# A change to a kernel

A Trainium2 kernel in Tile. Each change is traced through the code before it is run; then its result is given, and at the end why.

## The inputs

From the reference program:

~~~python
D_MODEL = 1024
BATCH = 1
SEQ = 512
DEPTH = 2
CHUNK = 64
RET_HEADS = 4
RET_DK = 128
RET_DV = 256
CA_HEADS = 8
CA_DH = 64
CA_LEFT_CHUNKS = 8
REL_CLIP = 256
DA_HEADS = 4
DA_DH = 64
Q_BLOCK = 128
FFN_HIDDEN = -(-8 * D_MODEL // (3 * 256)) * 256
ROPE_THETA = 10000.0
LN_EPS = 1e-5
NEG_INF = -1e30
DEEPNORM_ALPHA = (2.0 * DEPTH) ** 0.25
DEEPNORM_BETA = (8.0 * DEPTH) ** -0.25
N_BRANCHES = 3
RET_QK_W = RET_HEADS * RET_DK
RET_V_W = RET_HEADS * RET_DV
CA_W = CA_HEADS * CA_DH
DA_QK_W = 2 * DA_HEADS * DA_DH
DA_V_W = DA_HEADS * 2 * DA_DH
IN_WIDTHS = (RET_QK_W, RET_QK_W, RET_V_W, RET_V_W, CA_W, CA_W, CA_W, DA_QK_W, DA_QK_W, DA_V_W, N_BRANCHES * D_MODEL)
IN_IS_VALUE = (False, False, True, False, False, False, True, False, False, True, False)
IN_TOTAL = sum(IN_WIDTHS)
kernel_name = "hybrid_retention_chunkattn_diffattn_deepnorm"
~~~

The reference program's inputs, by name, type and shape:

~~~text
x: float32 [1, 512, 1024]
w_in: float32 [2, 1024, 9216]
ret_norm_g: float32 [2, 256]
ca_rel_bias: float32 [2, 8, 513]
da_lambda_q1: float32 [2, 64]
da_lambda_k1: float32 [2, 64]
da_lambda_q2: float32 [2, 64]
da_lambda_k2: float32 [2, 64]
da_norm_g: float32 [2, 128]
w_branch_a: float32 [2, 1024, 1024]
w_branch_b: float32 [2, 512, 1024]
w_branch_c: float32 [2, 512, 1024]
b_merge: float32 [2, 3072]
w_out: float32 [2, 1024, 1024]
ln1_g: float32 [2, 1024]
ln1_b: float32 [2, 1024]
w_ffn_in: float32 [2, 1024, 5632]
w_ffn_out: float32 [2, 2816, 1024]
ln2_g: float32 [2, 1024]
ln2_b: float32 [2, 1024]
~~~

## The kernel

This version passes the check below. Parts that the changes do not touch are left out, as marked.

~~~python
import functools
import math
from contextlib import ExitStack
import numpy as np
import concourse.bass as bass
import concourse.tile as tile
from concourse import mybir
from concourse._compat import with_exitstack
from concourse.masks import make_identity
F32 = mybir.dt.float32
F32R = mybir.dt.float32r
AF = mybir.ActivationFunctionType
ALU = mybir.AluOpType
P = 128
S = 512
D = 1024
NT = S // P
KT = D // P
DEPTH = 2
CHUNK = 64
RET_HEADS, RET_DK, RET_DV = 4, 128, 256
CA_HEADS, CA_DH = 8, 64
DA_HEADS, DA_DH = 4, 64
REL_CLIP = 256
FFN = 2816
FT = FFN // P
LN_EPS = 1e-5
NEG = -1e30
ALPHA = (2.0 * DEPTH) ** 0.25
ROPE_THETA = 10000.0
RQ, RK, RV, RG, CQ, CK, CV, DQ, DK, DV, GATE = (
    0, 512, 1024, 2048, 3072, 3584, 4096, 4608, 5120, 5632, 6144)
PACK = {0: (0, 0), 1: (1, 0), 3: (1, 384), 2: (2, 0)}
PACKW = [512, 512, 256]
EARLY = [(0, 0), (0, 1), (0, 2), (0, 3), (2, 0), (2, 1)]
NSLOT = 61
AHEAD = 3
NSTAGE = 4
GROUPS = [(0, 4), (8, 4)]
REST = 16
@with_exitstack
def trunk(ctx, tc, x_in, xT_in, w_in, ret_norm_g, da_norm_g, lq1, lk1, lq2, lk2, w_a, w_b, w_c, b_merge, w_out,
          ln1_g, ln1_b, w_ffn_in, w_ffn_out, ln2_g, ln2_b, rel, rope_ret, rope_da, decay, out):
    nc = tc.nc
    ctx.enter_context(nc.allow_low_precision("float32 operands are carried exactly as pairs of float32r"))
    cpool = ctx.enter_context(tc.tile_pool(name="cpool", bufs=1))
    small = ctx.enter_context(tc.tile_pool(name="small", bufs=6))
    gp = ctx.enter_context(tc.tile_pool(name="gp", bufs=NSLOT))
    wst = ctx.enter_context(tc.tile_pool(name="wst", bufs=NSTAGE))
    wsp = ctx.enter_context(tc.tile_pool(name="wsp", bufs=AHEAD))
    psp = ctx.enter_context(tc.tile_pool(name="psp", bufs=8, space=bass.MemoryType.PSUM))
    dram = ctx.enter_context(tc.tile_pool(name="dram", bufs=1, space=bass.MemoryType.DRAM))
    ident = cpool.tile([P, P], F32, name="ident")
    make_identity(nc, ident)
    saved = [dram.tile([S, D], F32, name=f"saved{i}") for i in range(2 * DEPTH - 1)]
# ... lines 56 to 59 left out
        return gp.tile([P, 512], dt, tag="g", name=name)
    def f(ap):
        return ap.bitcast(F32)
    def bank(name="ps"):
        return psp.tile([P, 512], F32, tag="ps", name=name)
    class Pair:
        def __init__(self, name="pr"):
            self.hi = g(F32R, name + "h")
            self.lo = g(F32R, name + "l")
# ... lines 69 to 72 left out
    def triangle(name):
        return [Pair(name), Pair(name), HalfPair(name)]
    def part_hi(hi, src, scale=None):
        if scale is None:
            nc.scalar.copy(hi, src)
        else:
            nc.scalar.activation(hi, src, AF.Copy if isinstance(scale, float) else AF.Identity, scale=scale)
    def part_lo(lo, src, hi, scale=None):
        if scale is None:
            nc.vector.tensor_sub(lo, src, f(hi))
        else:
            nc.vector.scalar_tensor_tensor(lo, src, scale, f(hi), op0=ALU.mult, op1=ALU.subtract)
    def split(pr, src, cols=slice(None), scale=None):
        part_hi(pr.hi[:, cols], src, scale)
        part_lo(pr.lo[:, cols], src, pr.hi[:, cols], scale)
    def mm3(ps, lh, ll, rh, rl, start, stop, onto=False):
        nc.tensor.matmul(ps, lh, rh, start=start, stop=False, skip_group_check=onto)
        nc.tensor.matmul(ps, lh, rl, start=False, stop=False, skip_group_check=onto)
        nc.tensor.matmul(ps, ll, rh, start=False, stop=stop, skip_group_check=onto)
    class Wt:
        def __init__(self, pieces, nk, later=False):
            ncol = sum(ap.shape[1] for ap in pieces)
            n = nk * ncol
            st = wst.tile([P, 2048], F32, tag="st", name="st")[:, :n].rearrange("p (k c) -> p k c", k=nk)
            hi = wsp.tile([P, 2048], F32R, tag="wh", name="wh")[:, :n]
# ... lines 98 to 105 left out
            for a in range(0, nk, h):
                self.split(a, min(a + h, nk))
# ... lines 108 to 113 left out
        def split(self, a, b):
            return [nc.scalar.copy(self.hi[:, a:b], self.st[:, a:b]),
                    nc.vector.tensor_sub(self.lo[:, a:b], self.st[:, a:b], f(self.hi[:, a:b]))]
    class Halves:
# ... lines 118 to 123 left out
            t = wst.tile([P, 2048], F32, tag="st", name="st")[:, :512 * self.kh]
# ... lines 125 to 127 left out
        def more(self, t, i, j):
            nc.gpsimd.dma_start(t, self.src(i, j), accum_op=ALU.add)
        def block(self, t):
            return Staged(t, self.kh)
# ... lines 132 to 134 left out
        def g(self):
            return self.block(self.__dict__.pop("c"))
    class Chain(Halves):
        def take(self, i, j):
            b = self.block(self.a)
            self.more(self.a, i, j)
            return b
        def m1(self):
# ... lines 143 to 148 left out
        def m2(self):
            return self.block(self.load(1, 0))
        def v(self):
            return self.block(self.load(1, 1))
        def h(self):
            return self.block(self.__dict__.pop("a"))
    class Close(Halves):
# ... lines 156 to 158 left out
        def m1(self):
            return self.block(self.load(0, 0))
        def v(self):
            self.d = self.load(1, 1)
            b = self.block(self.d)
            nc.vector.tensor_add(self.d, self.d, self.__dict__.pop("a"))
            return b
        def m2(self):
            self.e = self.load(1, 0)
            b = self.block(self.e)
            nc.vector.tensor_add(self.e, self.e, self.d)
            return b
        def y(self):
            return self.block(self.a)
        def x(self):
            return self.block(self.__dict__.pop("d"))
        def h(self):
            return self.block(self.__dict__.pop("e"))
# ... lines 177 to 180 left out
            self.hi = wsp.tile([P, 2048], F32R, tag="wh", name="wh")[:, :n].rearrange("p (k c) -> p k c", k=nk)
# ... lines 182 to 184 left out
    class Quarters:
        A, B = slice(0, 256), slice(256, 512)
        def __init__(self, p1=None, p2=None):
            self.use = {}
            if p1 is not None:
                self.put("m1", p1, self.A)
                self.put("m2", p2, self.A)
# ... lines 192 to 194 left out
        def sums(self, t1, t2, scale=None):
# ... lines 196 to 201 left out
            p12, p43 = Pair("s12"), Pair("s43")
            split(p12, sa, scale=scale)
            split(p43, sb, scale=scale)
            for name, pr, sl in (("y", p12, a), ("x", p12, b), ("v", p43, a), ("g", p43, b)):
                self.put(name, pr, sl)
    class Twins:
# ... lines 208 to 210 left out
        def put(self, name, pr):
            for i, q in enumerate(self.each):
                q.put(name, pr, slice(256 * i, 256 * i + 256))
        def part(self, name, src):
            pr = Pair("q" + name)
            split(pr, src)
            self.put(name, pr)
        def ready(self, a12):
            self.a12 = a12
            self.part("m1", self.a11)
            self.part("m2", a12)
# ... lines 222 to 235 left out
    def product(acts, name, j, wt, ps=None):
        onto, sl = ps is not None, slice(P * j, P * j + P)
        ps = ps if onto else bank("pf")
        for k in range(wt.nk):
            hi, lo = acts[k].use[name]
            mm3(ps, hi[:, sl], lo[:, sl], wt.hi[:, k], wt.lo[:, k], k == 0 and not onto, k == wt.nk - 1, onto)
        return ps
    def proj_T(act, wt, c0, nk=KT, ps=None, half=None):
        ps = bank("pt") if ps is None else ps
        sl = slice(0, S) if half is None else slice(256 * half, 256 * half + 256)
        for k in range(nk):
            a = act[k]
            mm3(ps[:, sl], wt.hi[:, k, c0:c0 + P], wt.lo[:, k, c0:c0 + P], a.hi[:, sl], a.lo[:, sl],
                k == 0, k == nk - 1)
        return ps
    def proj_T_half0(act, jobs, hooks):
        for k in range(KT):
# ... lines 253 to 255 left out
            for wt, c0, ps in jobs:
                mm3(ps[:, :256], wt.hi[:, k, c0:c0 + P], wt.lo[:, k, c0:c0 + P], a.hi[:, :256], a.lo[:, :256],
                    k == 0, k == KT - 1)
    def proj_N(act, wts, t, ps, k0=0, start=True, stop=True):
        sl = slice(P * t, P * t + P)
        rows = [(wt, k) for wt in wts for k in range(wt.nk)]
        for i, (wt, k) in enumerate(rows):
            a = act[k0 + i]
            mm3(ps, a.hi[:, sl], a.lo[:, sl], wt.hi[:, k], wt.lo[:, k], start and i == 0, stop and i == len(rows) - 1)
# ... lines 265 to 277 left out
    class QK:
        def __init__(self):
            self.q = [g(F32R, "qs") for _ in range(2)]
            self.k = [g(F32R, "ks") for _ in range(2)]
            self.kl = [g(F32R, "kl") for _ in range(2)]
            nc.gpsimd.memset(f(self.kl[0][B]), 0.0)
            nc.gpsimd.memset(f(self.kl[1][A]), 0.0)
        def set_q(self, src, scale):
            for q, own, oth in ((self.q[0], A, B), (self.q[1], B, A)):
                part_hi(q[own], src[own], scale)
                part_lo(q[oth], src[own], q[own], scale)
# ... lines 289 to 297 left out
    def softmax_num(qk, j, tb, E):
        sums = small.tile([P, NT], F32, tag="sums", name="sums")
        mx = small.tile([P, NT], F32, tag="mx", name="mx")
        for nt in range(NT - 1, -1, -1):
            w = P * (nt + 1)
            pk, c = PACK[NT - 1 - nt]
            ps = bank("psc")
# ... lines 305 to 307 left out
            nc.vector.tensor_tensor_reduce(out=e, in0=ps[:, :w], in1=tb[:, 0:w][:, ::-1], op0=ALU.add,
                                           op1=ALU.min, scale=1.0, scalar=3e38, accum_out=m)
            nc.scalar.activation(e, e, AF.Exp, bias=m, scale=-1.0, accum_out=sums[:, nt:nt + 1])
        return sums
    def transpose_triangle(E, pr):
        for b in range(3):
            ps = bank("ptr")
            for mt in range(NT):
# ... lines 316 to 318 left out
                for nt in range(mt, NT):
                    pk, c = PACK[NT - 1 - nt]
# ... lines 321 to 323 left out
            split(pr[b], ps[:, :w], cols=slice(0, w))
    def load_rows(dst, src):
        for hf in range(2):
            nc.sync.dma_start(dst[hf], src[:, 512 * hf:512 * hf + 512])
    def bcast_rows(src):
        r = [g(name="bc") for _ in range(2)]
        for hf in range(2):
            nc.sync.dma_start(r[hf], src[:, 512 * hf:512 * hf + 512].to_broadcast([P, 512]))
        return r
    class Norm:
        def __init__(self, z, gcol, bcol, gam, bet, xT, dst, rows=None):
            self.__dict__.update(z=z, gcol=gcol, bcol=bcol, gam=gam, bet=bet, xT=xT, dst=dst, rows=rows)
            self.st = [small.tile([P, 2, 6], F32, tag="bn", name="bn") for _ in range(NT)]
            self.banks = {}
        def stats(self, t, hf):
            nc.vector.bn_stats(self.st[t][:, hf], self.z[t][hf])
        def finish(self, t):
# ... lines 341 to 347 left out
            for hf, (z, bet) in enumerate(zip(self.z[t], self.bet)):
                nc.vector.scalar_tensor_tensor(z, z, rs[:, 0:1], bet, op0=ALU.mult, op1=ALU.add)
# ... lines 350 to 358 left out
        def transposes(self, t):
            hf, j = divmod(t, 2)
            if j == 0:
                self.banks[hf] = [bank("px") for _ in range(4)]
            for k in range(KT):
                ps = self.banks[hf][k // 2]
                o = 256 * (k % 2) + P * j
                nc.tensor.transpose(ps[:, o:o + P], self.z[t][k // 4][:, P * (k % 4):P * (k % 4) + P], ident)
        def transposes_of(self, hf, b):
            ps = bank("px")
            self.banks[hf] = {b: ps}
# ... lines 370 to 375 left out
        def to_T(self, hf, ks=range(KT)):
            cols = slice(256 * hf, 256 * hf + 256)
            for k in ks:
                if self.xT[k] is None:
                    self.xT[k] = Pair("xT")
                src = self.banks[hf][k // 2][:, 256 * (k % 2):256 * (k % 2) + 256]
# ... lines 382 to 387 left out
                nc.scalar.activation(t, src, AF.Identity, scale=self.gcol[:, k:k + 1], bias=self.bcol[:, k:k + 1])
                split(self.xT[k], t, cols=cols)
# ... lines 390 to 396 left out
    def item(specs, fn, *groups):
        items.append((specs, fn, groups))
    pending = []
    def between():
        if pending:
            for fn in pending.pop(0):
                fn()
    def run_items():
        ready, at = [], 0
        def fetch():
            nonlocal at
            specs, at = items[at][0], at + 1
            ready.append([])
            if at == 1:
                ready[-1] += first_blocks(*specs)
                return
            for sp in specs:
                ready[-1].append(sp() if callable(sp) else Wt(*sp))
        for i, (specs, fn, groups) in enumerate(items):
# ... lines 416 to 419 left out
            while pending:
                between()
    warm = bank("warm")
    for _ in range(16):
        nc.tensor.transpose(warm[:, :P], ident, ident)
    def first_blocks(*specs):
        wts = [Wt(*sp, later=True) for sp in specs]
        for k in range(0, KT, 2):
            for i, wt in enumerate(wts[:2]):
                wt.load(k, k + 2)
                xfs[0][k + i] = g(name="xf")
                nc.sync.dma_start(xfs[0][k + i], xT_in[P * (k + i):P * (k + i) + P])
        wts[2].load(0, KT)
        for k in range(0, KT, 2):
            for i, wt in enumerate(wts[:2]):
                src, pr = xfs[0][k + i], Pair("xT")
                xTs[0][k + i] = pr
                for ins in wt.split(k, k + 2):
# ... lines 438 to 440 left out
        for k in range(0, KT, KT // 2):
            for ins in wts[2].split(k, k + KT // 2):
                tc.keep_in_program_order(ins)
        return wts
    xTs = [[None] * KT for _ in range(DEPTH + 1)]
    xfs = [{} for _ in range(DEPTH + 1)]
    hooks = {}
    def layer(l):
        lambda_init = 0.8 - 0.6 * math.exp(-0.3 * l)
        xT, xf, xq = xTs[l], xfs[l], {}
# ... lines 451 to 459 left out
        def vectors():
# ... lines 461 to 463 left out
            for name, ap in (("bm", b_merge), ("rg", ret_norm_g), ("dg", da_norm_g), ("g1", ln1_g), ("b1", ln1_b),
                             ("g2", ln2_g), ("b2", ln2_b)):
# ... lines 466 to 509 left out
            def fn(wt):
                for j in range(2):
                    rqk_done(dst, 2 * hp + j, proj_T(xT, wt, P * j))
                    between()
            return [([wcols(base + 256 * hp, 256)], KT)], fn
        def u_first():
# ... lines 516 to 522 left out
            def whole(*wts):
                ret_tables()
                banks = [[bank("pt") for _ in range(2)] for _ in range(2)]
# ... lines 526 to 530 left out
                for i, w in enumerate(wts):
                    if i == 2:
                        vectors()
                    for j in range(2):
                        done(i, j, proj_T(xT, w, P * j) if i == 2 else banks[i][j])
            def halves(*wts):
                ret_tables()
                banks = [[bank("pt") for _ in range(2)] for _ in wts[:2]]
                proj_T_half0(xT, [(w, P * j, p[j]) for w, p in zip(wts, banks) for j in range(2)], {})
                banks.append([bank("pt") for _ in range(2)])
                proj_T_half0(xT, [(wts[2], P * j, banks[2][j]) for j in range(2)],
                             {2 * b: functools.partial(hooks[l], b) for b in range(4)})
                vectors()
                for i, (w, p) in enumerate(zip(wts, banks)):
# ... lines 545 to 549 left out
            def fn():
                xq[k].sums(xf.pop(k), xf.pop(k + 4))
            return fn
        def u_two(hv, acts, left_done, right_done):
            t, onto = {}, {"x": "m1", "g": "m1", "h": "m1", "v": "y"}
            def it(name, use):
                def fn(wt):
                    for j in range(2):
                        t[name, j] = ps = product(acts, name, j, wt, t.pop((onto.get(name), j), None))
                        if name in ("x", "g"):
                            t["m1", j] = ps
                        use(j, ps)
                        between()
# ... lines 563 to 568 left out
            def m2(j, ps):
# ... lines 570 to 582 left out
            use = {"m1": copy("c11"), "m2": m2, "y": copy("c22"), "v": copy("c12"), "x": x, "g": gg, "h": h}
            return {"c": hv.ahead_c, "a": getattr(hv, "ahead_a", None), **{k: it(k, fn) for k, fn in use.items()}}
        def rv_done(hp, t, c):
            rv[hp, t] = Pair("rv")
            split(rv[hp, t], c)
        def rg_done(hp, t, c):
            s = g(name="rg")
            nc.scalar.activation(s, c, AF.Tanh, scale=0.5)
            nc.vector.scalar_tensor_tensor(s, s, 1.0, c, op0=ALU.add, op1=ALU.mult)
# ... lines 592 to 594 left out
            def fn():
                dhs[h] = g(name="dh")
                nc.sync.dma_start(dhs[h], decay[h])
            return fn
        def s_r1(h):
            def fn():
                dh = dhs.pop(h)
                rp[h] = triangle("rp")
                q, k = rq.pop(h), rk.pop(h)
                for b in range(3):
                    tmp = g(name="rtmp")
                    for mt in range(NT):
                        if PACK[mt][0] != b:
                            continue
                        o, w = PACK[mt][1], S - P * mt
                        ps = bank("psr")
                        msl = slice(P * mt, P * mt + P)
                        mm3(ps[:, :w], k.hi[:, msl], k.lo[:, msl], q.hi[:, P * mt:], q.lo[:, P * mt:], True, True)
                        nc.vector.tensor_mul(tmp[:, o:o + w], ps[:, :w], dh[:, :w])
                    w = PACKW[b]
                    split(rp[h][b], tmp[:, :w], cols=slice(0, w))
            return fn
        def s_r2(h):
            def fn():
                pT = rp.pop(h)
                hp, hc = h // 2, slice(256 * (h % 2), 256 * (h % 2) + 256)
                ss = small.tile([P, NT], F32, tag="ss", name="ss")
                banks = []
                for t2 in range(2):
                    ps = bank("pro")
                    banks.append(ps)
# ... lines 626 to 637 left out
                rs = small.tile([P, NT], F32, tag="rsr", name="rsr")
                nc.vector.tensor_scalar(ss, ss, 4.0 / RET_DV, 4.0 * LN_EPS, op0=ALU.mult, op1=ALU.add)
                nc.gpsimd.tensor_tensor(rs, ss, mhalf, op=ALU.pow)
                os_ = []
                for t2 in range(2):
                    o = g(name="ro")
                    for j in range(2):
                        sl = slice(256 * j, 256 * j + 256)
                        nc.vector.scalar_tensor_tensor(o[:, sl], banks[t2][:, sl], rs[:, 2 * t2 + j:2 * t2 + j + 1],
# ... lines 647 to 651 left out
        def s_r3(h):
            def fn():
                os_ = rps.pop(h)
                for d in range(2):
                    ps = bank("prt")
                    for nt in range(NT):
                        nc.tensor.transpose(ps[:, P * nt:P * nt + P],
                                            os_[nt // 2][:, 256 * (nt % 2) + P * d:256 * (nt % 2) + P * d + P], ident)
                    oa[2 * h + d] = Pair("oa")
                    split(oa[2 * h + d], ps, scale=v["rg"][:, d:d + 1])
            return fn
        def v_away(dst, wd):
            def done(t, c):
                for hf in range(2):
# ... lines 666 to 670 left out
                    dst[t, hf] = dram.tile([P, 512], F32, name=f"v{l}_{wd}_{t}_{hf}")
# ... lines 672 to 674 left out
            def fn():
                for k, away in list(dst.items()):
                    dst[k] = g(F32R, "vhl")
                    nc.sync.dma_start(f(dst[k]), away)
# ... lines 679 to 684 left out
        def u_cqk(p):
            def fn(wt):
                cqk[p] = QK()
                cqk[p].set_q(proj_T(xT, wt, 0), -CA_DH ** -0.5)
                between()
                cqk[p].set_k(proj_T(xT, wt, P))
# ... lines 691 to 696 left out
        def s_c1(h):
            def fn():
                if h == 0:
                    bias_table(0)
                if h + 1 < CA_HEADS:
                    bias_table(h + 1)
                tb = ctb.pop(h)
                nc.vector.memset(tb[0:64, 0:64], -NEG)
                E = [g(name="cE") for _ in range(3)]
                sums = softmax_num(cqk[h // 2], h % 2, tb, E)
                r = small.tile([P, NT], F32, tag="rec", name="rec")
                nc.vector.reciprocal(r, sums)
                for nt in range(NT):
                    pk, c = PACK[NT - 1 - nt]
                    e = E[pk][:, c:c + P * (nt + 1)]
                    nc.vector.tensor_scalar_mul(e, e, r[:, nt:nt + 1])
                cE[h] = E
            return fn
        def s_c2(h):
            def fn():
                cP[h] = triangle("cP")
                transpose_triangle(cE.pop(h), cP[h])
            return fn
        def s_c3(h):
            def fn():
# ... lines 722 to 726 left out
                ps = bank("pco")
                for mt in range(NT):
# ... lines 729 to 733 left out
                    for x in ((hi, lo) if mt == 0 else (lo, hi)):
                        nc.tensor.matmul(*x, start=mt == 0 and x is hi, stop=mt == NT - 1 and x is hi)
# ... lines 736 to 738 left out
                if j:
                    ob[p] = Pair("ob")
                    split(ob[p], o_)
# ... lines 742 to 744 left out
        def u_dqk(h):
            def fn(wt):
                if "cd" not in tabs:
                    tabs["cd"], tabs["sd"], tabs["mask"] = g(name="cosd"), g(name="sind"), g(name="mask")
                    nc.sync.dma_start(tabs["cd"], rope_da[0])
                    nc.sync.dma_start(tabs["sd"], rope_da[1])
                    nc.vector.memset(tabs["mask"], 0.0)
                    nc.vector.memset(tabs["mask"][0:64, 0:64], -NEG)
                dqk[h] = QK()
                dqk[h].set_q(rotary(proj_T(xT, wt, 0), tabs["cd"], tabs["sd"], 32), -DA_DH ** -0.5)
                between()
                dqk[h].set_k(rotary(proj_T(xT, wt, P), tabs["cd"], tabs["sd"], 32))
            return [([wcols(DQ + P * h, P), wcols(DK + P * h, P)], KT)], fn
        def s_d0(h, j):
            def fn():
                e = [g(name="dE") for _ in range(3)]
                dE[h, j] = e, softmax_num(dqk[h], j, tabs["mask"], e)
                if j:
                    s_d1(h)()
            return fn
        def s_d1(h):
            def fn():
                (E0, S0), (E1, S1) = dE.pop((h, 0)), dE.pop((h, 1))
                R = small.tile([P, NT], F32, tag="rec", name="rec")
                nc.vector.reciprocal(R, S1)
                nc.vector.tensor_mul(R, R, S0)
                nc.vector.tensor_scalar_mul(R, R, v["nlam"])
                for nt in range(NT):
                    pk, c = PACK[NT - 1 - nt]
                    cs = slice(c, c + P * (nt + 1))
                    nc.vector.scalar_tensor_tensor(E0[pk][:, cs], E1[pk][:, cs], R[:, nt:nt + 1], E0[pk][:, cs],
                                                   op0=ALU.mult, op1=ALU.add)
                dE[h] = E0, S0
            return fn
        def s_d2(h):
            def fn():
                E, sums = dE.pop(h)
                dP[h] = triangle("dP"), sums
                transpose_triangle(E, dP[h][0])
            return fn
        def s_d3(h):
            def fn():
                pT, sums = dP.pop(h)
                ss = small.tile([P, NT], F32, tag="ss", name="ss")
                o_ = g(name="do")
                jk = g(name="junk")
                for t2 in range(2):
                    ps = bank("pdo")
# ... lines 793 to 806 left out
                for nt in range(NT):
                    sl = slice(P * nt, P * nt + P)
                    nc.scalar.activation(jk[:, sl], o_[:, sl], AF.Square, accum_out=ss[:, nt:nt + 1])
                rs = small.tile([P, NT], F32, tag="rsr", name="rsr")
                c2 = (1.0 - lambda_init) ** -2
                nc.vector.scalar_tensor_tensor(sums, sums, c2 * LN_EPS, sums, op0=ALU.mult, op1=ALU.mult)
                nc.vector.scalar_tensor_tensor(ss, ss, c2 / P, sums, op0=ALU.mult, op1=ALU.add)
                nc.gpsimd.tensor_tensor(rs, ss, mhalf, op=ALU.pow)
                for nt in range(NT):
# ... lines 816 to 819 left out
        def s_d4(h):
            def fn():
                o_ = dO.pop(h)
                ps = bank("pdt")
                for nt in range(NT):
                    sl = slice(P * nt, P * nt + P)
                    nc.tensor.transpose(ps[:, sl], o_[:, sl], ident)
                oc[h] = Pair("oc")
                split(oc[h], ps, scale=v["dg"][:, 0:1])
# ... lines 829 to 831 left out
        def gate_done(br, d, ps, away=True):
            t = g(name="th")
            nc.scalar.activation(t, ps, AF.Tanh, scale=0.5, bias=v["hb"][:, 8 * br + d:8 * br + d + 1])
            th[br, d] = t
            if away:
                th[br, d] = dram.tile([P, 512], F32, name=f"th{l}_{br}_{d}")
# ... lines 838 to 844 left out
        def u_gate(br, i):
            def fn(wt):
                for j in range(2):
                    gate_done(br, 2 * i + j, proj_T(xT, wt, P * j), (br, i) in EARLY)
                    between()
            return [([wcols(GATE + D * br + 256 * i, 256)], KT)], fn
        def u_branch(br, i):
            w = (w_a, w_b, w_c)[br][l]
            nk = w.shape[0] // P
            def fn(wt):
                act = (oa, ob, oc)[br]
                for j in range(2):
                    d = 2 * i + j
                    t = gate_of(br, d)
                    ps = proj_T(act, wt, P * j, nk=nk)
                    nc.vector.scalar_tensor_tensor(t, t, 1.0, ps, op0=ALU.add, op1=ALU.mult)
                    if br == 0:
                        acc[d] = t
                    else:
                        nc.vector.tensor_add(acc[d], acc[d], t)
                    if br == 2:
                        mg[d] = Pair("mg")
                        split(mg[d], acc.pop(d), scale=0.5)
                    between()
# ... lines 869 to 880 left out
        def u_rvg(hp):
            return u_two(Close(W, 0, 4, (RV + 512 * hp, RG + 512 * hp)), xq,
                         functools.partial(rv_done, hp), functools.partial(rg_done, hp))
        w, p, q = u_two(Close(W, 0, 4, (CV, DV)), xq, v_away(cv, 64), v_away(dv, 128)), u_rvg(0), u_rvg(1)
        for (specs, fn), *groups in [
            (u_first(),), (u_gate(0, 1), [s_q(0)], [s_q(1), w["a"]]), (w["m1"], [], [s_q(2)]), (u_gate(0, 2), [s_q(3), w["c"]]),
            (w["y"],), (w["v"],), (w["m2"], [lam]), (w["x"], [p["a"]]), (u_gate(0, 3),), (w["g"],), (w["h"], [p["c"]]),
            (p["m1"], [s_dh(0)]), (p["y"], [], [s_r1(0)]), (p["v"], [s_dh(1)]), (p["m2"], [], [s_r1(1)]),
            (p["x"], [q["a"]]), (u_rqk(rq, RQ, 1),), (p["g"], [q["c"]]), (p["h"],),
            (q["m1"], [], [s_r2(0)]), (q["y"], [s_r2(1)]), (u_rqk(rk, RK, 1), [], [s_r3(0)]),
            (q["v"], [s_dh(2)], [s_r3(1)]), (q["m2"], [], [s_r1(2)]), (q["x"], [s_dh(3)]), (u_cqk(0), [], [s_r1(3)]), (q["g"],), (q["h"],),
# ... lines 892 to 900 left out
        ]:
            item(specs, fn, *groups)
        x1 = {}
        x1T = [None] * KT
        x1f, x1q = {}, {}
        def residual(z, ps):
            nc.vector.scalar_tensor_tensor(z, z, ALPHA, ps, op0=ALU.mult, op1=ALU.add)
        def load_res(src):
            x1["z"] = [[g(name="z") for _ in range(2)] for _ in range(NT)]
            for t in range(NT):
                load_rows(x1["z"][t], src[P * t:P * t + P])
        def u_out0(i, banks):
            def fn(wt):
                if i == 0:
                    load_res(x_in if l == 0 else saved[2 * l - 1])
                    x1["n"] = Norm(x1["z"], v["g1"], v["b1"], bcast_rows(ln1_g[l:l + 1]), bcast_rows(ln1_b[l:l + 1]),
                                   x1T, saved[2 * l], x1f)
                    banks.extend(bank("pn") for _ in range(NT))
                for k in range(wt.nk):
                    m = mg[4 * i + k]
                    for t in range(NT):
                        sl = slice(P * t, P * t + P)
                        mm3(banks[t], m.hi[:, sl], m.lo[:, sl], wt.hi[:, k], wt.lo[:, k], i + k == 0,
                            4 * i + k == KT - 1)
                if i:
                    for t in range(NT):
                        residual(x1["z"][t][0], banks[t])
                        x1["n"].stats(t, 0)
            return rows_of(w_out[l], 0)[i:i + 1], fn
        def u_out1(*wts):
            n = x1["n"]
            for t in range(NT):
                ps = bank("po")
                proj_N(mg, wts, t, ps)
# ... lines 935 to 939 left out
                if t == 2:
                    n.to_T(0)
        banks0 = []
        for i in range(2):
            item(*u_out0(i, banks0))
        item(rows_of(w_out[l], 512), u_out1)
        hid = [None] * FT
        def ffn_spec(i):
            w = w_ffn_in[l]
            return ([w[:, P * i:P * i + P], w[:, FFN + P * i:FFN + P * i + P]], KT)
        last = l == DEPTH - 1
        x2 = {}
        def ffn_done(i, pg, pu):
            t = g(name="fth")
            nc.scalar.activation(t, pg, AF.Tanh, scale=0.5)
            nc.vector.scalar_tensor_tensor(t, t, 1.0, pg, op0=ALU.add, op1=ALU.mult)
            nc.vector.tensor_mul(t, t, pu)
            hid[i] = Pair("hid")
            split(hid[i], t, scale=0.5)
        nat, half = {}, {}
        def gate_half(pb, t, c):
            s = g(name="fth")
            nc.scalar.activation(s, c, AF.Tanh, scale=0.5)
            nc.vector.scalar_tensor_tensor(s, s, 1.0, c, op0=ALU.add, op1=ALU.mult)
            gated(pb, t, s)
        def gated(pb, t, c):
            if (pb, t) not in nat:
                nat[pb, t] = c
            else:
                nc.vector.tensor_mul(c, nat[pb, t], c)
                nat[pb, t] = c
        def s_turn(pb, hf):
            def fn():
                rows = [nat.pop((pb, 2 * hf + j)) for j in range(2)]
                for fp in range(2):
                    ps = bank("ph")
                    for i in range(2):
                        for j in range(2):
                            o, c = 256 * i + P * j, P * (2 * fp + i)
                            nc.tensor.transpose(ps[:, o:o + P], rows[j][:, c:c + P], ident)
                    t = half[pb, hf, fp] = g(name="hf")
                    nc.scalar.activation(t, ps, AF.Copy, scale=0.5)
            return fn
        twins = {}
        def s_ready(gi, fp):
            def fn():
                pa, pc, k = 2 * gi, 2 * gi + 1, 8 * gi + 2 * fp
                tw = twins[gi, fp] = Twins(half.pop((pa, 0, fp)), half.pop((pa, 1, fp)))
                tw.ready(half.pop((pc, 0, fp)))
                hid[k], hid[k + 1] = tw.each
            return fn
        def s_differ(gi, fp):
            def fn():
                twins[gi, fp].difference(half.pop((2 * gi + 1, 1, fp)))
            return fn
        def s_sums(gi, fp):
            def fn():
                twins[gi, fp].sums()
            return fn
        def s_rest(gi, fp):
            def fn():
                twins.pop((gi, fp)).rest()
            return fn
        def s_x1(k):
            def fn():
                if k == 0:
                    x1q.update({i: Quarters(x1T[i], x1T[i + 4]) for i in range(4)})
                x1q[k].sums(x1f.pop(k), x1f.pop(k + 4))
            return fn
        def s_natural(*ts):
            def fn():
                for t in ts:
                    x1["n"].natural(t)
            return fn
        def u_fin(pb, kind):
            return u_two(kind(w_ffn_in[l], 0, 4, (512 * pb, FFN + 512 * pb)), x1q,
                         functools.partial(gate_half, pb), functools.partial(gated, pb))
        def u_ffn_first(ids):
            def fn(*wts):
                n = len(ids)
                pg, pu = [bank("pt") for _ in range(n)], [bank("pt") for _ in range(n)]
                proj_T_half0(x1T, [(wts[i], P * j, p[i]) for i in range(n) for j, p in enumerate((pg, pu))],
                             {KT // 2: lambda: (x1["n"].transposes(3), x1["n"].to_T(1))})
                for i in range(n):
                    proj_T(x1T, wts[i], 0, ps=pg[i], half=1)
                    proj_T(x1T, wts[i], P, ps=pu[i], half=1)
                    ffn_done(ids[i], pg[i], pu[i])
            return [ffn_spec(i) for i in ids], fn
        def u_ffn(i):
            def fn(wt):
                pg = proj_T(x1T, wt, 0)
                pu = proj_T(x1T, wt, P)
                ffn_done(i, pg, pu)
            return [ffn_spec(i)], fn
        def plus(t, hf, ps, op, final=False):
            z = x1["z"][t][hf]
            if (t, hf) in x2["fresh"]:
                x2["fresh"].remove((t, hf))
                nc.vector.scalar_tensor_tensor(z, z, ALPHA, ps, op0=ALU.mult, op1=op)
            else:
                nc.vector.tensor_tensor(z, z, ps, op=op)
            if final:
                x2["n"].stats(t, hf)
        def fout_items(gi):
            r0, kh = GROUPS[gi]
            hv = Chain(w_ffn_out[l], r0, kh)
            w = {}
            def it(name, *adds):
                def fn(wt):
                    if name == "m1" and gi == 0:
                        load_res(saved[2 * l])
                        x2["fresh"] = {(t, hf) for t in range(NT) for hf in range(2)}
                    on = {"x": "m1", "g": "m1", "h": "m1", "v": "y"}.get(name, name)
                    for j in range(2):
                        w[on, j] = product([hid[r0 + k] for k in range(kh)], name, j, wt, w.pop((on, j), None))
                        for i, hf, op in adds:
                            plus(2 * i + j, hf, w[on, j], op)
                        if name in ("m2", "v", "h"):
                            w.pop((on, j))
                return [getattr(hv, name)], fn
            add, sub = ALU.add, ALU.subtract
            return {"c": hv.ahead_c, "m1": it("m1", (0, 0, add)), "y": it("y", (1, 1, add)), "x": it("x", (0, 1, sub)),
                    "m2": it("m2", (0, 0, add)), "v": it("v", (0, 1, add)), "g": it("g", (1, 1, sub)), "h": it("h", (1, 0, add))}
        def fout_rest(hf):
            banks = {}
            specs = rows_of(w_ffn_out[l], 512 * hf, REST, FT - REST)
            def block(kb):
                def fn(wt):
                    if kb == 0:
                        x2["n"] = Norm(x1["z"], v["g2"], v["b2"], bcast_rows(ln2_g[l:l + 1]),
                                       bcast_rows(ln2_b[l:l + 1]), xTs[l + 1], out if last else saved[2 * l + 1], xfs[l + 1])
                        banks[0] = [bank("pf") for _ in range(NT)]
                    end = kb == len(specs) - 1
                    for t in range(NT):
                        proj_N(hid, [wt], t, banks[0][t], REST + 4 * kb, kb == 0, end)
                        if end:
                            plus(t, 0, banks[0][t], ALU.add, True)
                return fn
            def chase(*wts):
                n = x2["n"]
                for t in range(NT):
                    ps = bank("pf")
                    proj_N(hid, wts, t, ps, REST)
                    if t in (1, 2) and not last:
                        n.transposes(t - 1)
                    plus(t, 1, ps, ALU.add, True)
                    if last:
                        n.finish(t)
                    else:
                        n.normalise(t)
                        if t == 2:
                            n.to_T(0)
            return [([sp], block(kb)) for kb, sp in enumerate(specs)] if hf == 0 else [(specs, chase)]
        p, q, r, u = u_fin(0, Chain), u_fin(1, Close), u_fin(2, Chain), u_fin(3, Close)
        o, w = fout_items(0), fout_items(1)
        for (specs, fn), *groups in [
            (u_ffn_first([16, 17]), [s_natural(0)], [s_x1(0)]), (p["m1"], [s_x1(1)], [s_x1(2)]),
            (u_ffn(18), [s_x1(3), s_natural(1)], [p["c"]]), (p["m2"], [s_natural(2)], [s_natural(3)]), (p["y"],),
            (p["v"], [q["a"]]), (u_ffn(19),), (p["x"],), (q["m1"],), (p["g"], [s_turn(0, 0)]), (p["h"],),
            (q["y"], [q["c"]]), (q["v"], [s_turn(0, 1)]), (q["m2"],), (q["x"],), (r["m1"],), (q["g"], [s_turn(1, 0)]), (q["h"],),
            (r["y"],), (r["m2"], [s_turn(1, 1)], [r["c"]]), (r["v"], [u["a"]]), (r["x"],), (u["m1"],), (r["g"], [s_turn(2, 0)]),
            (r["h"], [s_ready(0, 0)], [s_ready(0, 1)]),
            (u["y"], [u["c"]]), (u["v"], [s_turn(2, 1)]), (u["m2"],), (u["x"],),
            (o["m1"], [s_differ(0, 0)], [s_differ(0, 1)]), (u["g"], [s_turn(3, 0)]), (u["h"], [s_sums(0, 0)], [s_sums(0, 1)]),
            (o["m2"],), (o["y"], [s_turn(3, 1)], [o["c"]]), (u_ffn(20), [s_rest(0, 0)], [s_rest(0, 1)]), (o["v"], [s_ready(1, 0)], [s_ready(1, 1)]),
            (o["x"],), (w["m1"], [s_differ(1, 0)], [s_differ(1, 1)]), (o["g"],), (o["h"], [s_sums(1, 0)], [s_sums(1, 1)]),
            (w["m2"], [s_rest(1, 0)], [s_rest(1, 1)]), (w["y"], [w["c"]]), (u_ffn(21),), (w["v"],), (w["x"],),
            (w["g"],), (w["h"],),
        ]:
            item(specs, fn, *groups)
        for it in fout_rest(0) + fout_rest(1):
            item(*it)
        def hook(b):
            x2["n"].transposes_of(1, b)
            if b == 3:
                for t in range(NT):
                    x2["n"].natural(t)
        hooks[l + 1] = hook
    for l in range(DEPTH):
        layer(l)
    run_items()
def _tables():
    def rope(d):
        inv = (ROPE_THETA ** (-np.arange(0, d, 2) / d)).astype(np.float32)
        ang = (np.arange(S, dtype=np.float32)[:, None] * inv[None, :]).astype(np.float32).T.astype(np.float64)
        cos, sin = np.cos(ang), np.sin(ang)
        n = P // d
        return np.ascontiguousarray(np.stack([
            np.concatenate([cos, cos] * n, 0), np.concatenate([-sin, sin] * n, 0)]).astype(np.float32))
# ... lines 1129 to 1134 left out
def kernel(**inputs):
# ... lines 1136 to 1146 left out
    names = ["x", "xT", "w_in", "ret_norm_g", "da_norm_g", "da_lambda_q1", "da_lambda_k1", "da_lambda_q2", "da_lambda_k2",
             "w_branch_a", "w_branch_b", "w_branch_c", "b_merge", "w_out", "ln1_g", "ln1_b", "w_ffn_in", "w_ffn_out",
             "ln2_g", "ln2_b", "rel", "rope_ret", "rope_da", "decay"]
# ... lines 1150 to 1160 left out
~~~

## The check

Each version is built for the chip and then run in the instruction-level simulator with its race detector on. The run must end, and the outputs must be finite and agree with the reference within bounds. A version can fail by a data race, a semaphore race, a deadlock, NaN or inf, wrong values, a read of memory that it has not written, or a refusal by the build. The simulator fills memory that was never written with NaN and refuses most reads of bytes that still belong to an earlier tile. Tile gives a tile its slot at its first write; tiles of one tag take their slots in the order in which the code first writes them, while other ready work may be reordered; a deadlock over slots is found when the kernel is built.

## Change 1, to the kernel above

~~~diff
--- before.py
+++ after.py
@@ -33,7 +33,7 @@
 PACK = {0: (0, 0), 1: (1, 0), 3: (1, 384), 2: (2, 0)}
 PACKW = [512, 512, 256]
 EARLY = [(0, 0), (0, 1), (0, 2), (0, 3), (2, 0), (2, 1)]
-NSLOT = 61
+NSLOT = 54
 AHEAD = 3
 NSTAGE = 4
 GROUPS = [(0, 4), (8, 4)]
~~~

### Trace

1. The diff has one hunk. `NSLOT = 61` becomes `NSLOT = 54`. It reaches `gp = ... tile_pool(name="gp", bufs=NSLOT)`, whose single tag `"g"` carries every `[P, 512]` 4-byte tile of that pool: x transposes, Quarters sums, heads, hidden units and residual rows. No shape, bank, index or semaphore line changes.

2. Space. One slot is 512 * 4 = 2048 bytes per partition. The pool falls from 61 * 2048 = 124928 to 54 * 2048 = 110592 bytes. The need only shrinks, so an out-of-space refusal is closed.

3. Wrong data. Could fewer slots make a tile overwrite a live one? Slots come from the pool, and a new tile waits for the release, which depends on all accessors of the old tile. Reuse is therefore ordered. The remaining question is whether more than 54 tiles must be live at once with no earlier release possible.

4. Unit sizes. `Pair` holds `g(F32R, name + "h")` and `g(F32R, name + "l")`, 2 slots. `Quarters.sums` makes `p12` and `p43`, 4 slots, so the four entries of `x1q` take 16. `load_res` makes 2 * 4 = 8. `QK` takes 2 + 2 + 2 = 6. `Twins.part` takes 2.

5. First trips, layer 0. `first_blocks` holds 8 `xf` tiles and 8 pairs of `xT`, which is 24. The sums for k = 0..3 each add 4 and pop two `xf`, leaving 16 + 16 = 32 for `xT` and `xq`, plus tables, the `rq` and `rk` pairs of heads 0 and 1 (8) and the two `c11` copies. That fits in 54.

6. Middle of attention, at `(u_cqk(0), [], [s_r1(3)])`. `xT` takes 16. The `p43` pairs of `xq` (names `v`, `g`) take 8, since `q["g"]` follows. `oa` of heads 0 and 1 takes 4 pairs, 8. `cqk[0]` takes 6. The high-half and low-half pairs of `rp[2]` take at least 4 before its `HalfPair`, whose lines are left out, and `rp[3]` the same. The inputs of head 3, `rq` and `rk`, take 4, with `dh` 1 and `tmp` 1 while it runs. That is about 52, before the `rv[1, t]` pairs already finished, their Strassen copies and the half pairs. The point is close to or above 54, but left-out lines hide the exact sum.

7. Feed-forward, at `(o["m1"], [s_differ(0, 0)], [s_differ(0, 1)])`. `x1T` takes 16, held for `u_ffn(20)` and `u_ffn(21)`. `hid[16..19]` takes 8, held for `fout_rest`. The `p43` pairs of `x1q` take 8, held for `u["g"]`. `tw.ready` for fp 0 and 1 has made `m1` and `m2`, 8. That is 40.

8. Same point, raw tiles. `half[1, 1, fp]` is 2, popped by `s_differ`. The second argument of each `Twins(...)` is `half[0, 1, fp]`; `ready` does not split it, so it waits for a later step: 2. `s_turn(2, 0)` and `s_turn(2, 1)` left 4, popped by `s_ready(1, ·)`. The running total is 48.

9. Then `load_res(saved[2 * l])` writes 8 new `z` tiles: 56, above 54. Not yet counted are the block-3 rows in `nat[3, t]`, due to be turned by `s_turn(3, 0)` and `s_turn(3, 1)`, and `a11` with `a12`, if the left-out lines of `Twins` read them again. With 4 gate rows the total is about 60, close to the old 61.

10. Can other work free slots first? `u["g"]` is written later, but its matmuls need no `g` tile, so reordering might release the 8 `p43` slots: about 60 - 8 = 52 there. The reprieve is narrow. `s_differ` and the later copies need new tiles whose first writes come after those of `z`; `a11` and `a12` may add 4, giving 56. `x1T` cannot leave before `u_ffn(20)`, whose `fth` tile queues behind the same tag. `hid[16..19]` cannot leave before `fout_rest`.

11. Form of failure. If the next tile waits for a release whose reader itself waits for a tile later in the tag's order, the build finds the cycle. The spills `v_away` and `EARLY` show a schedule arranged around slot pressure, consistent with the counts.

12. Weighing. Races, NaN and wrong values have no route, since allocation alone changes. Two places stand near or above 54, the written-order count reaching 56 from mostly printed lines. The forecast is a slot deadlock at build; the doubt lies in left-out lifetimes and in how far reordering frees slots.

Verdict before the run: it deadlocks (chance of passing: 14 in 100).

### Result

The version deadlocked.

~~~text
DeadlockException: Deadlock detected!
Tile rqkl_1311 (needed by I-1313, InstTensorTensor from kernel.py::82) is waiting for a slot of tag 'g' of pool 'gp' (bufs=54); all of that tag's slots are held by cosr_189, rg_1252, rg_1271, rot_1306, rp_1093, rp_1205, rph_1089, rph_1091, rph_1201, rph_1203, rpl_1090, rpl_1092, rpl_1202, rpl_1204, rqkh_1310, rvh_1179, rvh_1197, rvl_1180, rvl_1198, s12h_472, s12h_515, s12h_566, s12h_616, s12l_473, s12l_516, s12l_567, s12l_617, s43h_474, s43h_517, s43h_568, s43h_618, s43l_475, s43l_518, s43l_569, s43l_619, sinr_190, tc22_1072, tc22_1087, xTh_137, xTh_143, xTh_149, xTh_155, xTh_161, xTh_167, xTh [cut]
Tile wh_1600 (needed by I-1602, InstTensorCopy from kernel.py::183) is waiting for a slot of tag 'wh' (without tag= or offset=, a tile's tag is its name) of pool 'wsp' (bufs=3); all of that tag's slots are held by wh_1391, wh_1428, wh_1515.
Tile pro_1536 (needed by I-1537, InstMatmult from kernel.py::89) is waiting for a slot of tag 'ps' of pool 'psp' (bufs=8); all of that tag's slots are held by pf_1020, pf_1037, pf_1435, pf_1450, pf_1520, pro_1466, pro_1479, pt_1314.
Tile st_1970 (needed by I-1973, InstDMACopy from kernel.py::112) is waiting for a slot of tag 'st' (without tag= or offset=, a tile's tag is its name) of pool 'wst' (bufs=4); all of that tag's slots are held by st_1372, st_1513, st_1598, st_1747.
If the tiles on a line above must be live at the same time, raise bufs= for their tag or give some of them another tag.
  line 1157, in kernel: with tile.TileContext(nc) as tc:
~~~

## Why change 1 failed

Another version passed the same check. Against the failing version (the hunks that bear on the fault; 5 others are left out):

~~~diff
--- before.py
+++ after.py
@@ -33,7 +33,7 @@
 PACK = {0: (0, 0), 1: (1, 0), 3: (1, 384), 2: (2, 0)}
 PACKW = [512, 512, 256]
 EARLY = [(0, 0), (0, 1), (0, 2), (0, 3), (2, 0), (2, 1)]
-NSLOT = 54
+NSLOT = 61
 AHEAD = 3
 NSTAGE = 4
 GROUPS = [(0, 4), (8, 4)]
~~~

`NSLOT = 54` sets `bufs` of pool `gp`, whose one tag `"g"` serves every `[P, 512]` tile of that pool. The message says that all 54 slots are held and that `rqkl_1311`, needed by a TensorTensor, waits for one; its partner `rqkh_1310` already has a slot. So the stall is inside a rotary pair of layer 0. Its number lies after the `rg` tiles of `p["x"]` and before `pro_1466`, the first named bank of `s_r2`, which places it at `(u_rqk(rq, RQ, 1),)`.

The named holders, before the list is cut, are `cosr`, `sinr`, two `rg`, `rot_1306`, ten `rp` tiles, `rqkh_1310`, four `rv` tiles, sixteen `s12`/`s43` tiles, `tc22_1072` and `tc22_1087`: 38, followed by `xTh` tiles. Eight `xT` pairs would make 16 more, 54 in all, which is every slot.

The other lines show stalls in tags `wh`, `ps` and `st` as well: no weight buffer or bank frees either. The rule comes from the message and the stated slot behaviour: a tile needs a slot at its first write, tiles of one tag are first written in code order, so later work that needs a new tile of this tag cannot overtake the waiting one to free a slot.

Of the repair, only `NSLOT = 61` bears on this place. It supplies the slots the schedule needs, a real cure of the shortage. The kernel printed above, which differs from the failing version in this line alone, also passes.

On a chip. The build stops while the instructions are being ordered, so no program exists and nothing reaches a chip.

The trace in hindsight. The forecast was right, the place only partly. Step 11 named the mechanism and step 6 the attention stretch, but the weight in steps 7 to 12 fell on the feed-forward, which the message does not name. Step 6 adds up correctly as a lower bound: its items are 16 + 8 + 8 + 6 + 4 + 4 + 4 + 1 + 1 = 52, with the half pairs left out. The message shows five tiles for each `rp`, four of the two pairs and one for the `HalfPair`. Step 6 picks a point after the actual stall, and no step counts the item `(u_rqk(rq, RQ, 1),)`, where both halves of `xq`, two `rp` triangles and `xT` are live together. Step 9 counts "4 gate rows" on a guess, and steps 6 and 9 rest on left-out lines. The result settles that 54 slots are too few; whether the feed-forward would stall as well was not run.

To carry over. When `bufs` of a shared tag is cut, add up the tiles live at each dense stretch of the item list, in the order of first writes, starting with the earliest stretch near the new limit.
